# Expert weight streaming: separate load semaphores and release points for the gate/up part and the down part of each weight slot

A Trainium2 kernel in raw Bass, reviewed for correctness before it was run.

## The reference

~~~python
import math
import jax
import jax.numpy as jnp
from jax import lax
import numpy as np
D_MODEL = 1024
BATCH = 1
SEQ = 512
DEPTH = 1
N_HEADS_A = 8
HEAD_DIM = 64
Q_RANK = 256
KV_RANK = 128
N_IDX_HEADS = 8
IDX_DIM = 64
TOPK_MAX = 256
Q_BLOCK = 128
REL_BUCKETS = 32
REL_MAX_DIST = 128
CONV_CH = 256
CONV_WIDTH = 3
N_MEM = 256
N_MEM_HEADS = 4
MIX_A = N_HEADS_A * HEAD_DIM
MIX_C = N_MEM_HEADS * HEAD_DIM
MIX_WIDTH = MIX_A + CONV_CH + MIX_C
IN_SIZES = (Q_RANK, KV_RANK, IDX_DIM, N_IDX_HEADS, CONV_CH, CONV_CH, CONV_CH, MIX_C)
IN_COLS = Q_RANK + KV_RANK + IDX_DIM + N_IDX_HEADS + 3 * CONV_CH + MIX_C
N_EXPERTS = 64
N_GROUPS = 8
TOPK_GROUPS = 4
TOP_K = 8
D_EXPERT = 256
ROUTED_SCALE = 2.5
MOE_BLOCK = 256
ALPHA = (2.0 * DEPTH) ** 0.25
BETA = (8.0 * DEPTH) ** -0.25
LN_EPS = 1e-5
RMS_EPS = 1e-6
kernel_name = 'hybrid_dsa_shortconv_memxattn_moe_deepnorm'
def layer_norm(x, g, b):
    xf = x.astype(jnp.float32)
    mu = jnp.mean(xf, axis=-1, keepdims=True)
    var = jnp.mean(jnp.square(xf - mu), axis=-1, keepdims=True)
    return ((xf - mu) * lax.rsqrt(var + LN_EPS) * g.astype(jnp.float32) + b.astype(jnp.float32)).astype(x.dtype)
def rms_norm(x, g):
    xf = x.astype(jnp.float32)
    return (xf * lax.rsqrt(jnp.mean(jnp.square(xf), axis=-1, keepdims=True) + RMS_EPS) * g.astype(jnp.float32)).astype(x.dtype)
def t5_bucket(rel):
    n = jnp.maximum(rel, 0)
    max_exact = REL_BUCKETS // 2
    nf = jnp.maximum(n.astype(jnp.float32), 1.0)
    large = max_exact + (jnp.log(nf / max_exact) / math.log(REL_MAX_DIST / max_exact) * (REL_BUCKETS - max_exact)).astype(jnp.int32)
    large = jnp.minimum(large, REL_BUCKETS - 1)
    return jnp.where(n < max_exact, n, large)
def swiglu(h, wg, wu, wd):
    return (jax.nn.silu(h @ wg) * (h @ wu)) @ wd
def dsa_attention(c_q, c_kv, k_idx, idx_w, w_uq, w_uk, w_uv, w_qidx, rel_bias):
    B, S, _ = c_q.shape
    k_sel = min(TOPK_MAX, S // 4)
    nb = S // Q_BLOCK
    q = jnp.einsum('bsr,rhd->bshd', c_q, w_uq)
    q_lat = jnp.einsum('bshd,chd->bshc', q, w_uk) * (HEAD_DIM ** -0.5)
    q_idx = jnp.einsum('bsr,rhd->bshd', c_q, w_qidx)
    idx_w = idx_w * (N_IDX_HEADS ** -0.5 * IDX_DIM ** -0.5)
    kpos = jnp.arange(S)
    def blocks(a):
        return a.reshape((B, nb, Q_BLOCK) + a.shape[2:]).swapaxes(0, 1)
    def attend_block(args):
        ql, qi, wi, start = args
        qpos = start + jnp.arange(Q_BLOCK)
        dots = jnp.einsum('bqhd,bsd->bqhs', qi, k_idx).astype(jnp.float32)
        score = jnp.einsum('bqhs,bqh->bqs', jax.nn.relu(dots), wi.astype(jnp.float32))
        score = jnp.where(kpos[None, None, :] <= qpos[None, :, None], score, -jnp.inf)
        _, sel = lax.top_k(score, k_sel)
        kv_sel = jax.vmap(lambda c, i: c[i])(c_kv, sel)
        rel = qpos[None, :, None] - sel
        bias = jnp.moveaxis(rel_bias[t5_bucket(rel)], -1, -2)
        logits = jnp.einsum('bqhc,bqkc->bqhk', ql, kv_sel).astype(jnp.float32) + bias.astype(jnp.float32)
        logits = jnp.where((rel >= 0)[:, :, None, :], logits, -jnp.inf)
        p = jax.nn.softmax(logits, axis=-1).astype(kv_sel.dtype)
        return jnp.einsum('bqhk,bqkc->bqhc', p, kv_sel)
    starts = jnp.arange(nb, dtype=jnp.int32) * Q_BLOCK
    o_lat = lax.map(attend_block, (blocks(q_lat), blocks(q_idx), blocks(idx_w), starts))
    o_lat = o_lat.swapaxes(0, 1).reshape(B, S, N_HEADS_A, KV_RANK)
    o = jnp.einsum('bshc,chd->bshd', o_lat, w_uv)
    return o.reshape(B, S, MIX_A)
def short_conv(b_gate, c_gate, h, conv_w):
    S = h.shape[1]
    u = c_gate * h
    u_pad = jnp.pad(u, ((0, 0), (CONV_WIDTH - 1, 0), (0, 0)))
    y = conv_w[0] * u_pad[:, 0:S]
    for j in range(1, CONV_WIDTH):
        y = y + conv_w[j] * u_pad[:, j:j + S]
    return b_gate * y
def memory_attention(q_in, mem, w_mem_k, w_mem_v):
    B, S, _ = q_in.shape
    q = q_in.reshape(B, S, N_MEM_HEADS, HEAD_DIM)
    k = (mem @ w_mem_k).reshape(B, -1, N_MEM_HEADS, HEAD_DIM)
    v = (mem @ w_mem_v).reshape(B, -1, N_MEM_HEADS, HEAD_DIM)
    logits = jnp.einsum('bshd,bmhd->bhsm', q, k).astype(jnp.float32) * (HEAD_DIM ** -0.5)
    p = jax.nn.softmax(logits, axis=-1).astype(v.dtype)
    return jnp.einsum('bhsm,bmhd->bshd', p, v).reshape(B, S, MIX_C)
def route(xt, w_router, router_bias):
    T = xt.shape[0]
    s = jax.nn.sigmoid(xt.astype(jnp.float32) @ w_router.astype(jnp.float32))
    s_choice = s + router_bias.astype(jnp.float32)
    grp = s_choice.reshape(T, N_GROUPS, N_EXPERTS // N_GROUPS)
    grp_score = jnp.sum(lax.top_k(grp, 2)[0], axis=-1)
    _, gidx = lax.top_k(grp_score, TOPK_GROUPS)
    gmask = jnp.any(gidx[..., None] == jnp.arange(N_GROUPS), axis=-2)
    emask = jnp.repeat(gmask, N_EXPERTS // N_GROUPS, axis=-1)
    _, top_idx = lax.top_k(jnp.where(emask, s_choice, -jnp.inf), TOP_K)
    top_s = jnp.take_along_axis(s, top_idx, axis=-1)
    top_w = top_s / jnp.sum(top_s, axis=-1, keepdims=True) * ROUTED_SCALE
    return top_idx, top_w
def routed_experts(xt, top_idx, top_w, w_gate, w_up, w_down):
    T, D = xt.shape
    n_slots = T * TOP_K
    flat_e = top_idx.reshape(-1)
    order = jnp.argsort(flat_e)
    sorted_e = flat_e[order]
    counts = jnp.bincount(flat_e, length=N_EXPERTS)
    padded = (counts + MOE_BLOCK - 1) // MOE_BLOCK * MOE_BLOCK
    pad_end = jnp.cumsum(padded)
    pad_start = pad_end - padded
    grp_start = jnp.cumsum(counts) - counts
    dest = pad_start[sorted_e] + (jnp.arange(n_slots) - grp_start[sorted_e])
    n_blocks = -(-n_slots // MOE_BLOCK) + N_EXPERTS
    n_rows = n_blocks * MOE_BLOCK
    row_tok = jnp.full((n_rows,), T, jnp.int32).at[dest].set((order // TOP_K).astype(jnp.int32))
    row_w = jnp.zeros((n_rows,), xt.dtype).at[dest].set(top_w.reshape(-1)[order])
    block_e = jnp.minimum(jnp.searchsorted(pad_end, jnp.arange(n_blocks) * MOE_BLOCK, side='right'), N_EXPERTS - 1)
    xt_pad = jnp.concatenate([xt, jnp.zeros((1, D), xt.dtype)], axis=0)
    def expert_block(acc, blk):
        tok, wt, e = blk
        y = swiglu(xt_pad[tok], w_gate[e], w_up[e], w_down[e]) * wt[:, None]
        return acc.at[tok].add(y), None
    acc, _ = lax.scan(expert_block, jnp.zeros((T + 1, D), xt.dtype),
                      (row_tok.reshape(n_blocks, MOE_BLOCK), row_w.reshape(n_blocks, MOE_BLOCK), block_e))
    return acc[:T]
def moe_ffn(x, w_router, router_bias, w_e_gate, w_e_up, w_e_down, w_s_gate, w_s_up, w_s_down):
    B, S, D = x.shape
    xt = x.reshape(B * S, D)
    top_idx, top_w = route(xt, w_router, router_bias)
    routed = routed_experts(xt, top_idx, top_w.astype(xt.dtype), w_e_gate, w_e_up, w_e_down)
    shared = swiglu(xt, w_s_gate, w_s_up, w_s_down)
    return (routed + shared).reshape(B, S, D)
def hybrid_layer(x, mem, w_in, q_norm_g, kv_norm_g, w_uq, w_uk, w_uv, w_qidx, rel_bias, conv_w,
                 w_mem_k, w_mem_v, w_out, ln1_g, ln1_b, w_router, router_bias, w_e_gate, w_e_up,
                 w_e_down, w_s_gate, w_s_up, w_s_down, ln2_g, ln2_b):
    proj = x @ w_in
    c_q, c_kv, k_idx, idx_w, g_b, g_c, h_conv, q_mem = jnp.split(proj, np.cumsum(IN_SIZES)[:-1], axis=-1)
    c_q = rms_norm(c_q, q_norm_g)
    c_kv = rms_norm(c_kv, kv_norm_g)
    y_a = dsa_attention(c_q, c_kv, k_idx, idx_w, w_uq, w_uk, w_uv, w_qidx, rel_bias)
    y_b = short_conv(g_b, g_c, h_conv, conv_w)
    y_c = memory_attention(q_mem, mem, w_mem_k, w_mem_v)
    mix = jnp.concatenate([y_a, y_b, y_c], axis=-1) @ w_out
    x = layer_norm(ALPHA * x + mix, ln1_g, ln1_b)
    ffn = moe_ffn(x, w_router, router_bias, w_e_gate, w_e_up, w_e_down, w_s_gate, w_s_up, w_s_down)
    return layer_norm(ALPHA * x + ffn, ln2_g, ln2_b)
def setup_inputs(seed: int = 0) -> dict:
    key = jax.random.key(seed)
    ks = iter(jax.random.split(key, 32))
    L = DEPTH
    def nrm(shape, fan_in, scale=1.0):
        return jax.random.normal(next(ks), shape, jnp.float32) * (scale * fan_in ** -0.5)
    def gain(shape):
        return 1.0 + 0.05 * jax.random.normal(next(ks), shape, jnp.float32)
    def small(shape, s):
        return s * jax.random.normal(next(ks), shape, jnp.float32)
    return {
        'x': jax.random.normal(next(ks), (BATCH, SEQ, D_MODEL), jnp.float32),
        'mem': jax.random.normal(next(ks), (BATCH, N_MEM, D_MODEL), jnp.float32),
        'w_in': nrm((L, D_MODEL, IN_COLS), D_MODEL),
        'q_norm_g': gain((L, Q_RANK)),
        'kv_norm_g': gain((L, KV_RANK)),
        'w_uq': nrm((L, Q_RANK, N_HEADS_A, HEAD_DIM), Q_RANK),
        'w_uk': nrm((L, KV_RANK, N_HEADS_A, HEAD_DIM), KV_RANK),
        'w_uv': nrm((L, KV_RANK, N_HEADS_A, HEAD_DIM), KV_RANK, BETA),
        'w_qidx': nrm((L, Q_RANK, N_IDX_HEADS, IDX_DIM), Q_RANK),
        'rel_bias': small((REL_BUCKETS, N_HEADS_A), 0.5),
        'conv_w': nrm((L, CONV_WIDTH, CONV_CH), CONV_WIDTH),
        'w_mem_k': nrm((L, D_MODEL, MIX_C), D_MODEL),
        'w_mem_v': nrm((L, D_MODEL, MIX_C), D_MODEL, BETA),
        'w_out': nrm((L, MIX_WIDTH, D_MODEL), MIX_WIDTH, BETA),
        'ln1_g': gain((L, D_MODEL)),
        'ln1_b': small((L, D_MODEL), 0.02),
        'w_router': nrm((L, D_MODEL, N_EXPERTS), D_MODEL),
        'router_bias': small((L, N_EXPERTS), 0.01),
        'w_e_gate': nrm((L, N_EXPERTS, D_MODEL, D_EXPERT), D_MODEL),
        'w_e_up': nrm((L, N_EXPERTS, D_MODEL, D_EXPERT), D_MODEL),
        'w_e_down': nrm((L, N_EXPERTS, D_EXPERT, D_MODEL), D_EXPERT, BETA),
        'w_s_gate': nrm((L, D_MODEL, D_EXPERT), D_MODEL),
        'w_s_up': nrm((L, D_MODEL, D_EXPERT), D_MODEL),
        'w_s_down': nrm((L, D_EXPERT, D_MODEL), D_EXPERT, BETA),
        'ln2_g': gain((L, D_MODEL)),
        'ln2_b': small((L, D_MODEL), 0.02),
    }
def reference(x, mem, w_in, q_norm_g, kv_norm_g, w_uq, w_uk, w_uv, w_qidx, rel_bias, conv_w,
              w_mem_k, w_mem_v, w_out, ln1_g, ln1_b, w_router, router_bias, w_e_gate, w_e_up,
              w_e_down, w_s_gate, w_s_up, w_s_down, ln2_g, ln2_b):
    for l in range(DEPTH):
        x = hybrid_layer(x, mem, w_in[l], q_norm_g[l], kv_norm_g[l], w_uq[l], w_uk[l], w_uv[l], w_qidx[l],
                         rel_bias, conv_w[l], w_mem_k[l], w_mem_v[l], w_out[l], ln1_g[l], ln1_b[l],
                         w_router[l], router_bias[l], w_e_gate[l], w_e_up[l], w_e_down[l],
                         w_s_gate[l], w_s_up[l], w_s_down[l], ln2_g[l], ln2_b[l])
    return x
_drawn_inputs = setup_inputs
def setup_inputs(seed=0):
    import zlib
    import numpy as np
    out = dict(_drawn_inputs(seed))
    spreads = {}
    factors = {'kv_norm_g': 3.637, 'ln2_b': 2.812}
    for name, (base, spread) in spreads.items():
        noise = np.random.default_rng([zlib.crc32(name.encode()), seed]).standard_normal(out[name].shape)
        drawn = base * np.exp(spread * noise) if base else spread * noise
        out[name] = jnp.asarray(drawn.astype(out[name].dtype))
    for name, factor in factors.items():
        out[name] = (out[name] * factor).astype(out[name].dtype)
    return out
~~~

## The kernel before

This version passed the check below.

Parts that the change does not touch are left out, as marked.

~~~python
import math
from contextlib import ExitStack
import concourse.bass as bass
import numpy as np
from concourse import mybir
F32 = mybir.dt.float32
BF16 = mybir.dt.bfloat16
F32R = mybir.dt.float32r
U32 = mybir.dt.uint32
I32 = mybir.dt.int32
ALU = mybir.AluOpType
ACT = mybir.ActivationFunctionType
AX = mybir.AxisListType
P = 128
T, D = 512, 1024
TB = T // P
DK = D // P
M = 256
MB = M // P
QR, KVR, IDX, NI = 256, 128, 64, 8
H, HD = 8, 64
CC = 256
MH = 4
TOKEN_COLS = QR + KVR + IDX + NI
CHAN_COLS = 3 * CC + MH * HD
IN_COLS = TOKEN_COLS + CHAN_COLS
TOPK = min(256, T // 4)
BUCKETS, MAX_DIST = 32, 128
E, G, TOPG, TOPE = 64, 8, 4, 8
EG = E // G
FE = 256
CAP = 96
ROUNDS = -(-T // CAP)
SLOTS = 4
AHEAD = 4
UNROLL = 8
SKEW = 640
ALPHA = 2.0 ** 0.25
LN_EPS, RMS_EPS = 1e-5, 1e-6
NEG = -3.0e38
TAKEN = -3.3e38
MIDWAY = -3.2e38
FAR = float(1 << 20)
HALF = T // 2
COLS = 5
KB = 1024
BASE = 16512
RING = 4
QBS = (3, 2, 1)
UNITS = [(q, g) for q in (1, 2, 3, 0) for g in range(2)]
FILLS_S = (
# ... lines 52 to 66 left out
FILLS_V = (
# ... lines 68 to 77 left out
NO_S = {f: n for n, f in enumerate(FILLS_S)}
NO_V = {f: n for n, f in enumerate(FILLS_V)}
# ... lines 80 to 90 left out
def build(nc, ctx, a, out):
    def at(name, kb, *shape, dt=F32):
        return nc.alloc_sbuf_tensor_at(name, [P, *shape], dt, offset=BASE + int(kb * KB))
    def sem(name):
        return ctx.enter_context(nc.semaphore(name))
    def dram(name, *shape):
        return nc.dram_tensor(name, shape, F32, kind="Internal").ap()
# ... lines 98 to 111 left out
    X = at("X", 96, TB, D)
# ... lines 113 to 121 left out
    B = at("B", 128, H, T)
# ... lines 123 to 165 left out
    W = [at(f"W{s}", 24 * s, 24 * KB // 4) for s in range(SLOTS)]
# ... lines 167 to 175 left out
    wd_hi = [at(f"wd_hi{i}", 96 + 8 * i, 2, D, dt=F32R) for i in range(2)]
    wd_lo = [at(f"wd_lo{s}", 24 * s + 16, 2, D, dt=F32R) for s in range(SLOTS)]
    sh_sg = at("sh_sg", 168, FE)
    sh_h = at("sh_h", 196.5, TB, FE)
    sh_hT = at("sh_hT", 200.5, 2, 2, P)
    sg_r = at("sg_r", 171, TB, E)
    sc = at("sc", 172, TB, E)
    rb = at("rb", 173, E)
    g8 = at("g8", 173.25, TB, G, 8)
    gs = at("gs", 174.25, TB, G)
    gtop = at("gtop", 174.375, TB, 8)
    gidx = at("gidx", 174.5, TB, 8, dt=U32)
    gif = at("gif", 174.625, TB, 8)
    gcmp = at("gcmp", 175, TB, G, TOPG)
    gmask = at("gmask", 175.5, TB, G)
    etop = at("etop", 175.625, TB, 8)
    cand = at("cand", 176, TB, E)
    taken = at("taken", 177, TB, E)
    wts = at("wts", 178, TB, E)
    wsum = at("wsum", 179, TB)
    wrec = at("wrec", 179.03125, TB)
    posm = at("posm", 179.5, TB, E)
    tri = at("tri", 190.5, P, dt=BF16)
    ones = at("ones", 190.75, P, dt=BF16)
    took = at("took", 191, TB, E, dt=BF16)
    iota_c = at("iota_c", 191.5, CAP)
    tok = at("tok", 192, TB)
    giota = at("giota", 192.0625, G)
    cnt = at("cnt", 192.125, 1)
    cnt_i = at("cnt_i", 192.15625, 1, dt=I32)
    idx_u = at("idx_u", 181.75, UNROLL, dt=U32)
    w_slot = at("w_slot", 182, UNROLL)
    tab = at("tab", 192.5, TB, E, COLS, dt=BF16)
    rest = at("rest", 186.5, TB, E)
    yr = [at(f"yr{i}", 48 + 16 * i, TB, D) for i in range(2)]
    g2 = at("g2", 168, D)
    b2 = at("b2", 152, D)
    bn2 = at("bn2", 173.5, TB, 2, 6)
    mv2 = at("mv2", 173.75, TB, 2)
    rstd2 = at("rstd2", 173.875, TB)
    shift2 = at("shift2", 173.90625, TB)
    bias_dram = dram("bias_rows", H, SKEW)
    x1_dram = dram("x1_rows", T, D)
    y_dram = [dram(f"y_rows{i}", T, D) for i in range(2)]
    bank = [ctx.enter_context(nc.psum_tensor(f"bank{i}", [P, 512], F32)) for i in range(8)]
    s_filled, s_emptied = sem("s_filled"), sem("s_emptied")
    v_filled, v_emptied = sem("v_filled"), sem("v_emptied")
    loaded = {n: sem(f"loaded_{n}") for n in (
        "x0", "x1", "x2", "x3", "w_tok", "w_chan", "mem", "wmk", "wmv", "uq", "qi", "uk", "uv", "bucket",
        "rel", "gq", "gkv", "cw", "bias", "w_out", "g1", "b1", "rt", "rb", "sh", "g2", "b2")}
    y_cleared = sem("y_cleared")
    bias_stored, x1_stored = sem("bias_stored"), sem("x1_stored")
    constants = sem("constants")
    squares = sem("squares")
    normed = sem("normed")
    scored = sem("scored")
    chosen = sem("chosen")
    x_hi, x_lo = sem("x_hi"), sem("x_lo")
    chan_his, chan_los = sem("chan_his"), sem("chan_los")
    mem_maxed, mem_normed = sem("mem_maxed"), sem("mem_normed")
    mem_exp = sem("mem_exp")
    conv = sem("conv")
    soft = sem("soft")
    att_exp = sem("att_exp")
    ln1 = sem("ln1")
    root1 = sem("root1")
    routed = sem("routed")
    tables = sem("tables")
    sh_silu = sem("sh_silu")
    w_loaded = [sem(f"w_loaded{s}") for s in range(SLOTS)]
    oh_made = sem("oh_made")
    idx_summed = sem("idx_summed")
    idx_made = sem("idx_made")
    pool_turns = sem("pool_turns")
    xg_clear = sem("xg_clear")
    gathered = [sem(f"gathered{i}") for i in range(4)]
    scattered = [sem(f"scattered{i}") for i in range(2)]
    xgT_summed = sem("xgT_summed")
    xgT_s, xgT_v = sem("xgT_s"), sem("xgT_v")
    gu_summed = sem("gu_summed")
    silu_made = sem("silu_made")
    h_made = sem("h_made")
    hT_summed = sem("hT_summed")
    hi_made, lo_made = sem("hi_made"), sem("lo_made")
    hT_padded = sem("hT_padded")
    hT_hi_made, hT_lo_made = sem("hT_hi_made"), sem("hT_lo_made")
    down_summed = sem("down_summed")
    y_s, y_v = sem("y_s"), sem("y_v")
    over = {n: sem(f"over_{n}") for n in (
        "shift", "w", "oh", "idxp", "idx", "gat", "xgTp", "xgTs", "xgTv", "gu", "silu", "h", "hTp", "hT", "dn", "ys", "yv", "sc")}
    rows_loaded = [[sem(f"rows_loaded{i}_{b}") for b in range(TB)] for i in range(2)]
    first_sum = sem("first_sum")
    other_sums = sem("other_sums")
    stats2 = sem("stats2")
    root2 = sem("root2")
    inverse2 = sem("inverse2")
    centred = sem("centred")
    gained = sem("gained")
    finished, finished_last = sem("finished"), sem("finished_last")
    stored = sem("stored")
    def fill_s(pe, f):
        n = NO_S[f]
        if n >= RING:
            pe.wait_ge(s_emptied, n - RING + 1)
        return bank[n % RING]
    def fill_v(pe, f):
        n = NO_V[f]
        if n >= RING:
            pe.wait_ge(v_emptied, n - RING + 1)
        return bank[RING + n % RING]
    def full_s(act, f):
        act.wait_ge(s_filled, NO_S[f] + 1)
        return bank[NO_S[f] % RING]
    def full_v(dve, f):
        dve.wait_ge(v_filled, NO_V[f] + 1)
        return bank[RING + NO_V[f] % RING]
    def emptied_s(eng, f):
        eng.wait_ge(s_emptied, NO_S[f] + 1)
    def emptied_v(eng, f):
        eng.wait_ge(v_emptied, NO_V[f] + 1)
    def wait_dma(eng, name, n=1):
        eng.wait_ge(loaded[name], 16 * n)
    NORMED = 2 + 1 + 2 * TB
    def scores_until(q, h):
        return QBS.index(q) * (NI + 1) + h + 1
    def chosen_after(r, phase, n):
        return (2 * r + phase) * len(QBS) + n + 1
    CONV = 7
    UNIT = 4 + 1 + 1 + 4
    units = UNITS
    def att_steps(i, n):
        if n <= 5:
            return 5 * (i + 1) + (UNIT - 5) * max(i - 1, 0) - 5 + n
        return 5 * min(i + 2, len(units)) + (UNIT - 5) * i + n - 5
    LN = 2 + 1 + 1 + 1 + 2
    def weights(slot):
        return slot[:, 0:4096].rearrange("p (g k f) -> p g k f", g=2, k=DK), slot[:, 4096:6144].rearrange("p (k n) -> p k n", k=2)
    sh_gu, sh_d = weights(sh_w)
    Wgu, Wd = zip(*[weights(w) for w in W])
    w_rows = lambda ap: ap.rearrange("(p k) n -> p k n", p=P)
    STATS = 1 + 2 + 1 + 1
    TAKEN_STEP = 1 + G + 1 + 1 + 1 + 1 + 1 + 1 + 1 + 1 + 1 + 1 + 1 + 1
    ROUTE = TAKEN_STEP + 1 + 3 + 3 + 5
    def slots4(b):
        return b[:, :].rearrange("p (k c) -> p k c", k=4)[:, :, 0:CAP]
    def slot_weight(buf):
        return w_slot[0:CAP, buf:buf + 1]
    def y_free(e, n):
        return (e - (n % 2)) * 8
    def run_experts(eng, step):
        for e in range(AHEAD):
            step(e, e, first=e == 0)
        with eng.Fori(0, (E - 2 * AHEAD) // UNROLL) as i:
            for n in range(AHEAD, AHEAD + UNROLL):
                step(i * UNROLL + n, n)
        for e in range(E - AHEAD, E):
            step(e, e % UNROLL, last=e == E - 1)
    block = ctx.enter_context(nc.Block())
    @block.sync
    def _(sp):
        x_rows = a["x"][0].rearrange("(b p) d -> p b d", p=P)
        win = w_rows(a["w_in"][0])
        for b in range(TB):
            if b == 2:
                sp.dma_start(w_in[:, :, 0:TOKEN_COLS], win[:, :, 0:TOKEN_COLS]).then_inc(loaded["w_tok"], 16)
            sp.dma_start(X[:, b, :], x_rows[:, b, :]).then_inc(loaded[f"x{b}"], 16)
        sp.dma_start(mem_sb[:, :, :], a["mem"][0].rearrange("(b p) d -> p b d", p=P)).then_inc(loaded["mem"], 16)
        sp.dma_start(wmk[:, :, :], w_rows(a["w_mem_k"][0])).then_inc(loaded["wmk"], 16)
        sp.dma_start(wmv[:, :, :], w_rows(a["w_mem_v"][0])).then_inc(loaded["wmv"], 16)
        for k in range(0, DK, 2):
            sp.dma_start(w_in[:, k:k + 2, TOKEN_COLS:], win[:, k:k + 2, TOKEN_COLS:]).then_inc(loaded["w_chan"], 16)
        wait_dma(sp, "bias")
        sp.wait_ge(s_filled, NO_S["gb", 1] + 1)
        sp.dma_start(w_out[:, :, :], a["w_out"][0].rearrange("(k p) n -> p k n", p=P)).then_inc(loaded["w_out"], 16)
        for name, dst, src in (("g1", g1, a["ln1_g"]), ("b1", b1, a["ln1_b"])):
            sp.dma_start(dst[:, :], src[0].partition_broadcast(P)).then_inc(loaded[name], 16)
        sp.dma_start(w_rt[:, :, :], w_rows(a["w_router"][0])).then_inc(loaded["rt"], 16)
        sp.wait_ge(s_filled, NO_S[("ol", *UNITS[-1])] + 1)
        sp.dma_start(sh_gu[:, 0, :, :], w_rows(a["w_s_gate"][0])).then_inc(loaded["sh"], 16)
        sp.dma_start(sh_gu[:, 1, :, :], w_rows(a["w_s_up"][0])).then_inc(loaded["sh"], 16)
        sp.dma_start(sh_d, w_rows(a["w_s_down"][0])).then_inc(loaded["sh"], 16)
        sp.dma_start(rb[:, :], a["router_bias"][0].partition_broadcast(P)).then_inc(loaded["rb"], 16)
        def row(t, e):
            return t[0][bass.ds(e, 1)].rearrange("e r n -> (e r) n")
        def load_e(e, s, done):
            sp.dma_start(Wgu[s][:, 0, :, :], w_rows(row(a["w_e_gate"], e))).then_inc(done, 16)
            sp.dma_start(Wgu[s][:, 1, :, :], w_rows(row(a["w_e_up"], e))).then_inc(done, 16)
            sp.dma_start(Wd[s], w_rows(row(a["w_e_down"], e))).then_inc(done, 16)
        sp.wait_ge(s_filled, NO_S["ya", 3] + 1)
        load_e(0, 2, w_loaded[2])
        load_e(1, 3, w_loaded[3])
        x1_rows = x1_dram.rearrange("(b p) d -> p b d", p=P)
        for b in range(TB):
            sp.wait_ge(ln1, LN * (b + 1))
            sp.dma_start(x1_rows[:, b, :], X[:, b, :]).then_inc(x1_stored, 16)
        sp.wait_ge(s_filled, NO_S["rt", TB - 1] + 1)
        load_e(2, 0, w_loaded[0])
        load_e(3, 1, w_loaded[1])
        sp.wait_ge(v_filled, NO_V["yd", TB - 1, 1] + 1)
        for name, dst, src in (("g2", g2, a["ln2_g"]), ("b2", b2, a["ln2_b"])):
            sp.dma_start(dst[:, :], src[0].partition_broadcast(P)).then_inc(loaded[name], 16)
        with sp.Fori(1, E // SLOTS) as i:
            for n in range(SLOTS):
                sp.wait_ge(down_summed, (i * SLOTS + (n + 1 - SLOTS)) * 2)
                load_e(i * SLOTS + n, (n + 2) % SLOTS, w_loaded[(n + 2) % SLOTS])
        def load_rows(i, b):
            sp.dma_start(yr[i][:, b, :], y_dram[i][b * P:(b + 1) * P, :]).then_inc(rows_loaded[i][b], 16)
        sp.wait_ge(scattered[0], 16 * (E // 2))
        load_rows(0, 0)
        sp.wait_ge(scattered[1], 16 * (E // 2))
        sp.wait_ge(over["shift"], 1)
        most = sp.value_load(cnt_i[0:1, 0:1], min_val=0, max_val=T)
        with sp.If(most > CAP):
            with sp.Fori(1, ROUNDS) as r:
                with sp.Fori(0, E) as e:
                    n = (r - 1) * E + e
                    sp.wait_ge(over["oh"], n + 1)
                    load_e(e, 0, over["w"])
            sp.wait_ge(over["sc"], 16 * (ROUNDS - 1) * E)
        load_rows(1, 0)
        for b in range(1, TB):
            load_rows(0, b)
            load_rows(1, b)
        out_rows = out[0].rearrange("(b p) d -> p b d", p=P)
        for b in range(TB):
            if b < TB - 1:
                sp.wait_ge(finished, b + 1)
            else:
                sp.wait_ge(finished_last, 1)
            sp.dma_start(out_rows[:, b, :], sh_acc[:, b, :]).then_inc(stored, 16)
        sp.wait_ge(stored, 16 * TB)
    @block.gpsimd
    def _(pool):
        pool.memset(ident[:, :], 0.0).then_inc(constants, 1)
        pool.memset(causal[:, :], 0.0).then_inc(constants, 1)
        pool.wait_ge(constants, 2)
        pool.affine_select(out=ident[:, :], in_=ident[:, :], compare_op=ALU.not_equal, fill=1.0,
                           base=0, pattern=[[-1, P]], channel_multiplier=1).then_inc(constants, 1)
        pool.affine_select(out=causal[:, :], in_=causal[:, :], compare_op=ALU.is_ge, fill=NEG,
                           base=0, pattern=[[-1, P]], channel_multiplier=1).then_inc(constants, 1)
        emptied_v(pool, ("bias", 1))
        pool.dma_start(bias_dram, rv[0:H, :]).then_inc(bias_stored, 16)
        pool.memset(zeros[:, :], 0.0).then_inc(constants, 1)
        pool.wait_ge(constants, 5)
        wait_dma(pool, "w_chan", DK // 2)
        for i in range(2):
            for b in range(TB):
                pool.dma_start(y_dram[i][b * P:(b + 1) * P, :].rearrange("p (j c) -> p j c", j=4),
                               zeros[:, :].unsqueeze(1).to_broadcast([P, 4, 256])).then_inc(y_cleared, 16)
        for k in range(DK // 2):
            pool.wait_ge(x_hi, k + 1)
            ks = slice(2 * k, 2 * k + 2)
            pool.tensor_tensor(xT_lo[:, ks, :], xT[:, ks, :], xT_hi[:, ks, :], ALU.subtract).then_inc(x_lo, 1)
        for k in range(DK):
            pool.wait_ge(chan_his, k + 1)
            pool.tensor_tensor(w_in_lo[:, k, TOKEN_COLS:], w_in[:, k, TOKEN_COLS:], chan_hi[:, k, :], ALU.subtract).then_inc(chan_los, 1)
        wait_dma(pool, "cw", 6)
        for c in range(2):
            emptied_s(pool, ("hc", c))
            pool.memset(u[:, c, 0:2], 0.0)
            pool.tensor_tensor(u[:, c, 2:], u[:, c, 2:], gcT[:, c, :], ALU.mult).then_inc(conv, 1)
            pool.wait_ge(conv, CONV * c + 1)
            pool.tensor_scalar(cv[:, c, :], u[:, c, 0:T], cw[:, c, 0:1], None, ALU.mult).then_inc(conv, 1)
            for j in (1, 2):
                if j == 2:
                    pool.wait_ge(conv, CONV * c + 4)
                pool.tensor_scalar(gcT[:, c, :], u[:, c, j:j + T], cw[:, c, j:j + 1], None, ALU.mult).then_inc(conv, 1)
                pool.wait_ge(conv, CONV * c + 2 * j + 1)
                pool.tensor_tensor(cv[:, c, :], cv[:, c, :], gcT[:, c, :], ALU.add).then_inc(conv, 1)
            pool.wait_ge(conv, CONV * c + 6)
            emptied_s(pool, ("gb", c))
            if c == 0:
                pool.wait_ge(scored, scores_until(QBS[-1], NI - 1))
            pool.tensor_tensor(mixT[:, 4 + c, :], cv[:, c, :], gbT[:, c, :], ALU.mult).then_inc(conv, 1)
        pool.wait_ge(bias_stored, 16)
        pool.wait_ge(s_filled, NO_S["gb", 1] + 1)
        skewed = bass.AP(bias_dram.tensor, 0, [[1, P], [SKEW, H], [1, T]])
        pool.dma_start(B[:, :, :], skewed).then_inc(loaded["bias"], 16)
        pool.wait_ge(s_filled, NO_S[("ol", *UNITS[-1])] + 1)
        pool.memset(ones[:, :], 1.0).then_inc(tables, 1)
        pool.memset(tri[:, :], 1.0).then_inc(tables, 1)
# ... lines 457 to 467 left out
        last_token = pool.to_reg(T - 1)
        def gather(buf, ibuf, done):
            pool.sem_inc(pool_turns, 1)
            pool.indirect_dma_start(out=xg[buf][0:CAP, :], out_offset=None, in_=x1_dram[:, :],
                                    in_offset=bass.IndirectOffsetOnAxis(ap=idx_u[0:CAP, ibuf:ibuf + 1], axis=0),
                                    bounds_check=last_token, oob_is_err=False).then_inc(done, 16)
        def scatter(buf, ibuf, done):
            pool.sem_inc(pool_turns, 1)
            pool.indirect_dma_start(out=y_dram[buf][:, :], out_offset=bass.IndirectOffsetOnAxis(ap=idx_u[0:CAP, ibuf:ibuf + 1], axis=0),
                                    in_=y[buf][0:CAP, :], in_offset=None, bounds_check=last_token, oob_is_err=False,
                                    compute_op=ALU.add).then_inc(done, 16)
        def gather_e(e, n):
            if isinstance(e, int) and e < AHEAD:
# ... lines 481 to 528 left out
    def _(act):
# ... lines 530 to 585 left out
        CHUNK_EVERY = 3
# ... lines 587 to 626 left out
            w = (q + 1) * P
            act.wait_ge(soft, att_steps(i, 5))
            for h in range(4):
                act.activation(lg[i % 3][:, h, 0:w], lg[i % 3][:, h, 0:w], ACT.Exp, bias=amax[:, i, h:h + 1],
                               accum_out=asum[:, i, h:h + 1]).then_inc(att_exp, 1)
        def latent_out(q, g):
            empty(("ol", q, g), olT[:, 4 * g:4 * g + 4, q * P:(q + 1) * P], view=four)
        att_exps(0)
        mem_output(0)
        mem_output(1)
        for i, (q, g) in enumerate(units):
            if i + 1 < len(units):
                att_exps(i + 1)
            if i == 0:
                act.wait_ge(conv, 2 * CONV)
            for s in range(q + 1):
                if i >= 2:
                    act.wait_ge(s_filled, NO_S[("ol", *units[i - 2])] + 1)
                empty(("pT", q, g, s), pT[i % 2][:, s, :])
            if i:
                latent_out(*units[i - 1])
        latent_out(*units[-1])
        for m in range(4):
            empty(("ya", m), mixT[:, m, :])
        def ln_root(b):
            act.wait_ge(ln1, LN * b + 4)
            act.activation(rstd[:, b:b + 1], rstd[:, b:b + 1], ACT.Sqrt).then_inc(root1, 1)
        def scores_of(b):
            empty(("x1T", b, 0), x1T[:, 0:4, b * P:(b + 1) * P], view=four)
            bk = full_s(act, ("rt", b))
            act.activation(sg_r[:, b, :], bk[:, 0:E], ACT.Sigmoid).then_inc(s_emptied, 1)
        def shared_silu(b):
            act.wait_ge(v_filled, NO_V["gu", b] + 1)
            if b:
                emptied_v(act, ("gu", b - 1))
            act.activation(sh_sg[:, :], bank[RING + NO_V["gu", b] % RING][:, 0:FE], ACT.Silu).then_inc(sh_silu, 1)
        def shared_hT(b):
            bk = full_s(act, ("shT", b))
            if b >= 2:
                act.wait_ge(v_filled, NO_V["yd", b - 2, 1] + 1)
            act.activation(sh_hT[:, b % 2, :, :], bk[:, 0:2 * P].rearrange("p (k t) -> p k t", k=2), ACT.Copy).then_inc(s_emptied, 1)
        for b in range(TB):
            ln_root(b)
            if b + 1 < TB:
                scores_of(b)
        shared_silu(0)
        shared_silu(1)
        scores_of(TB - 1)
        shared_hT(0)
        shared_silu(2)
        shared_hT(1)
        shared_silu(3)
        shared_hT(2)
        shared_hT(3)
        def finish_y(e, n, first=False):
            act.wait_ge(down_summed, e * 2 + 1)
            if not first:
                act.wait_ge(scattered[n % 2], y_free(e, n))
            act.activation(y[n % 2][0:CAP, 0:512], bank[5][0:CAP, :], ACT.Copy, scale=slot_weight(n % UNROLL)).then_inc(y_s, 1)
        def transpose_x(e, n):
            act.wait_ge(xgT_summed, e * 2 + 1)
            act.activation(xgT[n % 2][:, 0:4, :], slots4(bank[2]), ACT.Copy).then_inc(xgT_s, 1)
        def expert(e, n, first=False, last=False):
            act.wait_ge(w_loaded[(n + 2) % SLOTS], (e - n % SLOTS) * 12 + 48)
            if isinstance(e, int) and e < 2:
                emptied_v(act, ("yd", TB - 1, 1))
            else:
                act.wait_ge(down_summed, e * 2 - 2)
            act.activation(wd_hi[n % 2][:, :, :], Wd[(n + 2) % SLOTS], ACT.Copy).then_inc(hi_made, 1)
            act.wait_ge(gu_summed, e + 1)
            if not first:
                act.wait_ge(h_made, e)
            act.activation(sg[0:CAP, :], bank[0][0:CAP, 0:FE], ACT.Silu).then_inc(silu_made, 1)
            if not last:
                transpose_x(e + 1, n + 1)
            if not first:
                finish_y(e - 1, n - 1, first=isinstance(e, int) and e - 1 < 2)
            act.wait_ge(hT_summed, e + 1)
            if first:
                act.wait_ge(hT_padded, 2)
            else:
                act.wait_ge(down_summed, e * 2)
            act.activation(hT_hi[:, :, 0:CAP], slots4(bank[4])[:, 0:2, :], ACT.Copy).then_inc(hT_hi_made, 1)
        transpose_x(0, 0)
        run_experts(act, expert)
        finish_y(E - 1, E - 1)
        act.wait_ge(over["shift"], 1)
        most = act.value_load(cnt_i[0:1, 0:1], min_val=0, max_val=T)
        with act.If(most > CAP):
            with act.Fori(0, (ROUNDS - 1) * E) as n:
                act.wait_ge(over["xgTp"], n * 2 + 1)
                act.activation(xgT[0][:, 0:4, :], slots4(bank[2]), ACT.Copy).then_inc(over["xgTs"], 1)
                act.wait_ge(over["gu"], n + 1)
                act.activation(sg[0:CAP, :], bank[0][0:CAP, 0:FE], ACT.Silu).then_inc(over["silu"], 1)
                act.wait_ge(over["hTp"], n + 1)
                act.activation(hT[:, :, :], slots4(bank[4])[:, 0:2, :], ACT.Copy).then_inc(over["hT"], 1)
                act.wait_ge(over["dn"], n * 2 + 1)
                act.activation(y[1][0:CAP, 0:512], bank[5][0:CAP, :], ACT.Copy, scale=slot_weight(0)).then_inc(over["ys"], 1)
        for b in range(TB):
            act.wait_ge(stats2, STATS * (b + 1))
            act.activation(rstd2[:, b:b + 1], rstd2[:, b:b + 1], ACT.Sqrt).then_inc(root2, 1)
            act.wait_ge(inverse2, 2 * (b + 1))
            act.activation(sh_acc[:, b, :], sh_acc[:, b, :], ACT.Identity, scale=rstd2[:, b:b + 1],
                           bias=shift2[:, b:b + 1]).then_inc(centred, 1)
    @block.vector
    def _(dve):
        def empty(f, dst, view=None):
            b = full_v(dve, f)
            dve.tensor_copy(dst, view(b) if view else b[:, :]).then_inc(v_emptied, 1)
        def layer_norm(src, dst, stats, mean_var, r, gain, bias, done, start, root, roots):
            for c in range(2):
                dve.bn_stats(stats[:, c, :], src[:, c * 512:(c + 1) * 512]).then_inc(done, 1)
            dve.wait_ge(done, start + 2)
            dve.bn_aggr(mean_var, stats).then_inc(done, 1)
            dve.wait_ge(done, start + 3)
            dve.tensor_scalar(r, mean_var[:, 1:2], LN_EPS, None, ALU.add).then_inc(done, 1)
            dve.wait_ge(root, roots)
            dve.reciprocal(r, r).then_inc(done, 1)
            dve.wait_ge(done, start + 5)
            dve.scalar_tensor_tensor(src, src, mean_var[:, 0:1], gain, ALU.subtract, ALU.mult).then_inc(done, 1)
            dve.wait_ge(done, start + 6)
            dve.scalar_tensor_tensor(dst, src, r, bias, ALU.mult, ALU.add).then_inc(done, 1)
        empty(("bias", 0), rv[0:H, 0:512], view=lambda b: b[0:H, :])
        empty(("bias", 1), rv[0:H, 512:SKEW], view=lambda b: b[0:H, 0:SKEW - 512])
        four = lambda b: b[:, :].rearrange("p (k t) -> p k t", k=4)
        def x_half(b):
            empty(("xT", b, 1), xT[:, 4:8, b * P:(b + 1) * P], view=four)
# ... lines 754 to 941 left out
        def shared_add(b):
            for j in range(2):
                bk = full_v(dve, ("yd", b, j))
                dve.scalar_tensor_tensor(sh_acc[:, b, j * 512:(j + 1) * 512], X[:, b, j * 512:(j + 1) * 512], ALPHA, bk[:, :],
                                         ALU.mult, ALU.add).then_inc(v_emptied, 1)
        def slots_of(e, dst, done):
            dve.tensor_tensor(dst[:, :, :], iota_c[:, :].unsqueeze(1).to_broadcast([P, TB, CAP]),
                              posm[:, :, bass.ds(e, 1)].to_broadcast([P, TB, CAP]), ALU.is_equal).then_inc(done, 1)
        def weight_of(row, buf):
            return dve.reduce_sum(slot_weight(buf), row[:, 2:COLS], AX.X)
# ... lines 952 to 992 left out
        for b in range(1, TB):
            shared_add(b)
        def indices(buf, done):
            weight_of(bank[1][0:CAP, 0:COLS], buf).then_inc(done, 1)
            index_of(bank[1][0:CAP, 0:COLS], buf).then_inc(done, 1)
        def finish_y(e, n, first=False):
            dve.wait_ge(down_summed, e * 2 + 2)
# ... lines 1000 to 1012 left out
        def expert(e, n, first=False, last=False):
# ... lines 1014 to 1016 left out
            dve.wait_ge(hi_made, e + 1)
            s = (n + 2) % SLOTS
            dve.tensor_tensor(wd_lo[s][:, :, :], Wd[s], wd_hi[n % 2][:, :, :], ALU.subtract).then_inc(lo_made, 1)
            dve.wait_ge(silu_made, e + 1)
# ... lines 1021 to 1093 left out
    def _(pe):
# ... lines 1095 to 1275 left out
            router_logits(b - 1)
        wait_dma(pe, "sh", 3)
        shared_up(0)
        shared_up(1)
        x1_transposed(TB - 1)
        router_logits(TB - 1)
        shared_turned(0)
        shared_up(2)
        shared_down(0)
        pe.wait_ge(routed, ROUTE * (TB - 1) + TAKEN_STEP)
        bk = fill_v(pe, ("pos",))
        for b in range(TB):
            last = summed(bk[:, b * E:(b + 1) * E], [(ones[:, :], took[:, k, :]) for k in range(b)] + [(tri[:, :], took[:, b, :])])
        last.then_inc(v_filled, 1)
        summed(fill_v(pe, ("cnt",))[:, 0:E], [(ones[:, :], took[:, k, :]) for k in range(TB)]).then_inc(v_filled, 1)
        shared_turned(1)
        shared_up(3)
        pe.wait_ge(oh_made, AHEAD)
        bk = fill_v(pe, ("slots",))
        for e in range(AHEAD):
            last = slot_table(bk[0:CAP, COLS * e:COLS * (e + 1)], e, e)
        last.then_inc(v_filled, 1)
        shared_down(1)
        shared_turned(2)
        shared_turned(3)
        shared_down(2)
        shared_down(3)
        pe.wait_ge(s_emptied, len(FILLS_S))
        pe.wait_ge(v_emptied, len(FILLS_V))
        def tokens(buf, done):
            cols = xg[buf][0:CAP, :].rearrange("p (c k) -> p k c", k=DK)
            transposes(bank[2], [cols[:, k, :] for k in range(4)]).then_inc(done, 1)
            transposes(bank[3], [cols[:, k, :] for k in range(4, 8)]).then_inc(done, 1)
        h_cols = h_sb[0:CAP, :].rearrange("p (c k) -> p k c", k=2)
        def down(s, done):
            for j in range(2):
                summed(bank[5 + j][0:CAP, :], [(hT[:, k, :], Wd[s][:, k, j * 512:(j + 1) * 512]) for k in range(2)]).then_inc(done, 1)
        def tokens_e(e, n):
            pe.wait_ge(gathered[n % 4], (e - n % 4) * 4 + 16)
            if not (isinstance(e, int) and e == 0):
                pe.wait_ge(xgT_s, e)
                pe.wait_ge(xgT_v, e)
            tokens(n % 4, xgT_summed)
        def down_e(e, n, first=False):
            pe.wait_ge(lo_made, e + 1)
            pe.wait_ge(hT_lo_made, e + 1)
            if not first:
                pe.wait_ge(y_s, e)
                pe.wait_ge(y_v, e)
            s = (n + 2) % SLOTS
            for j in range(2):
                cols = slice(j * 512, (j + 1) * 512)
                summed(bank[5 + j][:, :], [pair for k in range(2) for pair in (
                    (hT_hi[:, k, :], wd_hi[n % 2][:, k, cols]), (hT_hi[:, k, :], wd_lo[s][:, k, cols]),
                    (hT_lo[:, k, :], wd_hi[n % 2][:, k, cols]))]).then_inc(down_summed, 1)
        def table_e(e, n, first=False):
            pe.wait_ge(oh_made, e + 1)
            if not first:
                pe.wait_ge(idx_made, (e - AHEAD) * 2)
            slot_table(bank[1][0:CAP, 0:COLS], e, n % AHEAD).then_inc(idx_summed, 1)
        def expert(e, n, first=False, last=False):
            tail = isinstance(e, int) and e >= E - AHEAD
            s = (n + 2) % SLOTS
            pe.wait_ge(w_loaded[s], (e - n % SLOTS) * 12 + 48)
            pe.wait_ge(xgT_s, e + 1)
            pe.wait_ge(xgT_v, e + 1)
            if not first:
                pe.wait_ge(h_made, e)
            gate_up(bank[0][0:CAP, :], xgT[n % 2], Wgu[s]).then_inc(gu_summed, 1)
            if not last:
                tokens_e(e + 1, n + 1)
            if not first:
                down_e(e - 1, n - 1, first=isinstance(e, int) and e == 1)
            if not tail:
                table_e(e + AHEAD, n + AHEAD, first=first)
            pe.wait_ge(h_made, e + 1)
            if not first:
                pe.wait_ge(hT_lo_made, e)
            transposes(bank[4], [h_cols[:, k, :] for k in range(2)]).then_inc(hT_summed, 1)
        tokens_e(0, 0)
        run_experts(pe, expert)
        down_e(E - 1, SLOTS - 1)
        pe.wait_ge(over["shift"], 1)
        most = pe.value_load(cnt_i[0:1, 0:1], min_val=0, max_val=T)
        with pe.If(most > CAP):
            with pe.Fori(1, ROUNDS) as r:
                with pe.Fori(0, E) as e:
                    n = (r - 1) * E + e
                    pe.wait_ge(over["oh"], n + 1)
                    slot_table(bank[1][0:CAP, 0:COLS], e, 0).then_inc(over["idxp"], 1)
                    pe.wait_ge(over["gat"], n * 16 + 16)
                    tokens(0, over["xgTp"])
                    pe.wait_ge(over["xgTs"], n + 1)
                    pe.wait_ge(over["xgTv"], n + 1)
                    pe.wait_ge(over["w"], n * 48 + 48)
                    gate_up(bank[0][0:CAP, :], xgT[0], Wgu[0]).then_inc(over["gu"], 1)
                    pe.wait_ge(over["h"], n + 1)
                    transposes(bank[4], [h_cols[:, k, :] for k in range(2)]).then_inc(over["hTp"], 1)
                    pe.wait_ge(over["hT"], n + 1)
                    down(0, over["dn"])
NAMES = ("x", "mem", "w_in", "q_norm_g", "kv_norm_g", "w_uq", "w_uk", "w_uv", "w_qidx", "rel_bias", "conv_w",
         "w_mem_k", "w_mem_v", "w_out", "ln1_g", "ln1_b", "w_router", "router_bias", "w_e_gate", "w_e_up",
         "w_e_down", "w_s_gate", "w_s_up", "w_s_down", "ln2_g", "ln2_b")
def kernel(**inputs):
    import concourse.bacc as bacc
    from concourse.bass_utils import run_bass_kernel_spmd
    nc = bacc.Bacc("TRN2", target_bir_lowering=False, num_devices=1)
    given = {n: np.ascontiguousarray(inputs[n]) for n in NAMES}
    given["buckets"] = bucket_table()
    arrays = {f"in_{n}": v for n, v in given.items()}
    aps = {n: nc.dram_tensor(f"in_{n}", v.shape, mybir.dt.from_np(v.dtype), kind="ExternalInput").ap() for n, v in given.items()}
    out = nc.dram_tensor("out_0", (1, T, D), F32, kind="ExternalOutput").ap()
    layer_kernel(nc, aps, out)
    r = run_bass_kernel_spmd(nc, [arrays], core_ids=[0])
    return r.results[0]["out_0"]
~~~

## The change

The four expert weight slots were refilled as a whole, only after the down projection of the slot's previous expert had finished. The change splits each refill in two. The gate and up matrices are fetched as soon as the previous expert's gate/up product is summed, and the down matrix is fetched once its down product is summed. Each part gets its own per-slot semaphore, so TensorE waits only for gate/up and ScalarE waits only for the down matrix that it rounds.

~~~diff
--- before.py
+++ after.py
@@ -241,9 +241,10 @@
     root1 = sem("root1")
     routed = sem("routed")
     tables = sem("tables")
     sh_silu = sem("sh_silu")
-    w_loaded = [sem(f"w_loaded{s}") for s in range(SLOTS)]
+    gu_loaded = [sem(f"gu_loaded{s}") for s in range(SLOTS)]
+    d_loaded = [sem(f"d_loaded{s}") for s in range(SLOTS)]
     oh_made = sem("oh_made")
     idx_summed = sem("idx_summed")
     idx_made = sem("idx_made")
     pool_turns = sem("pool_turns")
@@ -356,29 +357,37 @@
         sp.dma_start(sh_d, w_rows(a["w_s_down"][0])).then_inc(loaded["sh"], 16)
         sp.dma_start(rb[:, :], a["router_bias"][0].partition_broadcast(P)).then_inc(loaded["rb"], 16)
         def row(t, e):
             return t[0][bass.ds(e, 1)].rearrange("e r n -> (e r) n")
-        def load_e(e, s, done):
+        def load_gu(e, s, done):
             sp.dma_start(Wgu[s][:, 0, :, :], w_rows(row(a["w_e_gate"], e))).then_inc(done, 16)
             sp.dma_start(Wgu[s][:, 1, :, :], w_rows(row(a["w_e_up"], e))).then_inc(done, 16)
+        def load_d(e, s, done):
             sp.dma_start(Wd[s], w_rows(row(a["w_e_down"], e))).then_inc(done, 16)
+        def load_first(e):
+            s = (e + 2) % SLOTS
+            load_gu(e, s, gu_loaded[s])
+            load_d(e, s, d_loaded[s])
         sp.wait_ge(s_filled, NO_S["ya", 3] + 1)
-        load_e(0, 2, w_loaded[2])
-        load_e(1, 3, w_loaded[3])
+        load_first(0)
+        load_first(1)
         x1_rows = x1_dram.rearrange("(b p) d -> p b d", p=P)
         for b in range(TB):
             sp.wait_ge(ln1, LN * (b + 1))
             sp.dma_start(x1_rows[:, b, :], X[:, b, :]).then_inc(x1_stored, 16)
         sp.wait_ge(s_filled, NO_S["rt", TB - 1] + 1)
-        load_e(2, 0, w_loaded[0])
-        load_e(3, 1, w_loaded[1])
+        load_first(2)
+        load_first(3)
         sp.wait_ge(v_filled, NO_V["yd", TB - 1, 1] + 1)
         for name, dst, src in (("g2", g2, a["ln2_g"]), ("b2", b2, a["ln2_b"])):
             sp.dma_start(dst[:, :], src[0].partition_broadcast(P)).then_inc(loaded[name], 16)
         with sp.Fori(1, E // SLOTS) as i:
             for n in range(SLOTS):
+                s = (n + 2) % SLOTS
+                sp.wait_ge(gu_summed, i * SLOTS + (n + 1 - SLOTS))
+                load_gu(i * SLOTS + n, s, gu_loaded[s])
                 sp.wait_ge(down_summed, (i * SLOTS + (n + 1 - SLOTS)) * 2)
-                load_e(i * SLOTS + n, (n + 2) % SLOTS, w_loaded[(n + 2) % SLOTS])
+                load_d(i * SLOTS + n, s, d_loaded[s])
         def load_rows(i, b):
             sp.dma_start(yr[i][:, b, :], y_dram[i][b * P:(b + 1) * P, :]).then_inc(rows_loaded[i][b], 16)
         sp.wait_ge(scattered[0], 16 * (E // 2))
         load_rows(0, 0)
@@ -389,9 +398,10 @@
             with sp.Fori(1, ROUNDS) as r:
                 with sp.Fori(0, E) as e:
                     n = (r - 1) * E + e
                     sp.wait_ge(over["oh"], n + 1)
-                    load_e(e, 0, over["w"])
+                    load_gu(e, 0, over["w"])
+                    load_d(e, 0, over["w"])
             sp.wait_ge(over["sc"], 16 * (ROUNDS - 1) * E)
         load_rows(1, 0)
         for b in range(1, TB):
             load_rows(0, b)
@@ -686,9 +696,9 @@
         def transpose_x(e, n):
             act.wait_ge(xgT_summed, e * 2 + 1)
             act.activation(xgT[n % 2][:, 0:4, :], slots4(bank[2]), ACT.Copy).then_inc(xgT_s, 1)
         def expert(e, n, first=False, last=False):
-            act.wait_ge(w_loaded[(n + 2) % SLOTS], (e - n % SLOTS) * 12 + 48)
+            act.wait_ge(d_loaded[(n + 2) % SLOTS], (e - n % SLOTS) * 4 + 16)
             if isinstance(e, int) and e < 2:
                 emptied_v(act, ("yd", TB - 1, 1))
             else:
                 act.wait_ge(down_summed, e * 2 - 2)
@@ -1335,9 +1345,9 @@
             slot_table(bank[1][0:CAP, 0:COLS], e, n % AHEAD).then_inc(idx_summed, 1)
         def expert(e, n, first=False, last=False):
             tail = isinstance(e, int) and e >= E - AHEAD
             s = (n + 2) % SLOTS
-            pe.wait_ge(w_loaded[s], (e - n % SLOTS) * 12 + 48)
+            pe.wait_ge(gu_loaded[s], (e - n % SLOTS) * 8 + 32)
             pe.wait_ge(xgT_s, e + 1)
             pe.wait_ge(xgT_v, e + 1)
             if not first:
                 pe.wait_ge(h_made, e)
~~~

## The check

The check is the build for the chip, then a run in the instruction-level simulator with its race detector on. The run must end, and the outputs must be finite and agree with the reference within bounds. The ways it can end:

A. it passes
B. a data race: two accesses to the same memory (SBUF, PSUM or DRAM) that nothing orders, a PSUM bank conflict among them
C. a semaphore race: a wait that different increments can meet, or an increment or clear that is not ordered with a wait and can change what the wait sees
D. deadlock or hang: instructions wait on each other for ever, whether the build finds the cycle, the simulator stops, or the run times out
E. NaN or inf turns up in an output or on the way
F. wrong values: finite, but they differ from the reference by more than the check allows
G. a read of memory that was never written or still holds another tile's data, or an access out of bounds
H. the build refuses the kernel: no space, an operand or instruction that the hardware rules do not allow, or a check of the builder such as low-precision accumulation
I. the chip stops the program with an error

## The review, before the run

**Slot contents.** `W[s]` is 24 KB. `weights` gives columns 0:4096 (16 KB) to `Wgu[s]` and 4096:6144 (8 KB) to `Wd[s]`. `wd_lo[s]` sits at `24 * s + 16`, exactly on `Wd[s]`, so DVE subtracts in place. The two parts are disjoint, so refilling gate/up cannot touch `wd_lo[s]` while the down product still reads it.

**Gate/up reuse, the riskiest place.** In the expert loop the only visible reader of `Wgu[s]` is PE's `gate_up(bank[0][0:CAP, :], xgT[n % 2], Wgu[s]).then_inc(gu_summed, 1)`. Expert e reuses the slot of e-4. SP waits for `i * SLOTS + (n + 1 - SLOTS)`, which is e-3, the count after expert e-4's product. For e=4 that is 1 and for e=63 it is 60.

The increment must sit on the last matmul of the product. `gate_up` is not shown, but ScalarE already relies on the same increment before reading `bank[0]`. The Trainium skill's TensorE page says matmuls complete in program order, so earlier reads of the slot are also done.

**Down reuse.** `load_d` still waits for `down_summed` at (e-3)*2, two increments per expert. That count follows ScalarE's read (`hi_made`), DVE's in-place write (`lo_made`) and PE's reads of `wd_lo`.

**Who still waits for what.**
- PE no longer waits for the down DMA directly. `down_e` waits `lo_made`, DVE waits `hi_made`, and ScalarE waits `d_loaded`, so the chain is closed.
- ScalarE no longer waits for gate/up, which it never reads.
- DVE reads `Wd[s]` only after `dve.wait_ge(hi_made, e + 1)`.

**Semaphore counts.**
- `gu_loaded[s]` receives 2 × 16 per trip. The wait is `(e - n % SLOTS) * 8 + 32`: 32 for e=0, 64 for e=4, 512 for e=60, which is 16 trips × 32.
- `d_loaded[s]` receives 16 per trip. The wait is `* 4 + 16`: 16, 32, and 256 for e=60.
- In the rolled loop, `n % SLOTS` is right because `UNROLL` is a multiple of 4.

**Semaphore races.** The Trainium skill's DMA page warns that overlapping transfers on one semaphore can satisfy a wait early. Here gate and up share one, but the wait needs both full counts. The next pair on that semaphore is issued only after `gu_summed`, which follows PE's wait. The next `d_loaded` increments follow ScalarE's wait through `down_summed`. Keeping ScalarE on a joint semaphore would have been dangerous, because early gate/up increments could have met its wait. The split avoids that. `gu_summed` has PE as its only visible incrementer.

**First fills.** `load_first` uses `(e + 2) % SLOTS`, giving 0→2, 1→3, 2→0 and 3→1, as before. The guards on `ya` and `rt` are unchanged.

**Deadlock.** SP's order is gu(e), d(e), gu(e+1). The d wait is the old wait. The gu wait is weaker than the old one, since PE issues gate/up of e-4 before its down product. `load_d(e)` needs the down product of e-4, which PE runs in trip e-3 without needing anything loaded for expert e. No cycle arises.

**Tail and overflow.** `yr` covers 48–80 KB, on slots 2 and 3, and is still loaded after the `scattered` waits that follow experts 60 and 61. In the overflow rounds both helpers add to `over["w"]`, so 48 per trip still meets `n * 48 + 48`. Slot 0's last expert is 62, finished before `scattered[0]` reaches 512.

**Build.** Four semaphores are added, bringing the named ones to about 124, against the 256 on the core, of which some are reserved. The one new dynamic wait has the same form as the old, without the doubling. No visible use of `w_loaded` or `load_e` remains; a leftover in an omitted line would stop the build.

**Numerics.** Operands, matmul order and PSUM banks are unchanged.

**Least trust:** the early `load_gu` release on `gu_summed`, since `gate_up`'s body is not shown.

A 91%, B 3%, C 2%, D 1%, E 0.5%, F 0.5%, G 0.5%, H 1%, I 0.5%.

Forecast: A.

## The result

The version passed the check.

## Why

The check passed, which fits the ordering that can be read from the code. The change moves one set of writes earlier, the gate/up refill, and splits one semaphore family into two.

**Disjoint bytes.** `weights` puts gate/up in columns 0:4096 (16 KB) and down in 4096:6144 (8 KB). `wd_lo[s]` starts at `24 * s + 16`, exactly on the down part. While the down product of expert e-4 still reads `wd_lo[s]`, an early gate/up refill for expert e writes other bytes. Had `wd_lo` been laid over the gate/up part, `load_gu` could have overwritten it in use.

**Early release of gate/up.** SP waits `sp.wait_ge(gu_summed, i * SLOTS + (n + 1 - SLOTS))`. For e=4 that is 1, for e=63 it is 60: always e-3, the count once expert e-4's product is done. PE raises it with `gate_up(...).then_inc(gu_summed, 1)`. At e=4 a threshold one lower would be 0, and the DMA could have written the slot before expert 0's gate/up product had read it; for later e, SP's program order, described next, would still have held the DMA back.

SP's program order limits how early this is. Before `load_gu(e)`, SP has passed the `down_summed` wait of e-1, which needs expert e-5's down product. PE issues that in trip e-4, after `gate_up` of e-4. So inside the loop, after its first step, the gate/up wait is already met when SP reaches it.

**Down refill.** The wait `(i * SLOTS + (n + 1 - SLOTS)) * 2` is the old one. Behind it stands a chain: ScalarE waits `d_loaded` and raises `hi_made`, DVE waits that and raises `lo_made`, and `down_e` waits `lo_made` before raising `down_summed`. PE may therefore drop its direct wait for the down matrix. Taking `gu_summed` for this wait as well would have allowed a write over `Wd[s]` and `wd_lo[s]` before the down product.

**Counts.** `gu_loaded[s]` gains 32 per use of the slot. PE's `* 8 + 32` gives 32, 64, and 512 at e=60. `d_loaded[s]` gains 16, and ScalarE's `* 4 + 16` gives 16, 32, and 256 at e=60. Keeping `* 12 + 48` on either would have asked for more than ever arrives.

**Semaphore order.** The next increments of `gu_loaded[s]` need `gu_summed`, which follows PE's wait. Those of `d_loaded[s]` need `down_summed`, which follows ScalarE's wait through the chain. One joint semaphore would not have held with PE waiting for gate and up alone. ScalarE's wait for down could then still be open when increments of the next gate/up pair arrive, and a value of 32 could not tell PE whether gate and up had both landed.

**Progress.** The only added wait on SP is met no later than the old one. PE's down product of e-4 needs nothing loaded for e.

**Not settled.** `gate_up`'s body and parts of DVE's loop are left out. The pass agrees with `gu_summed` rising only at the end of the product, but the text does not show it. No slip named here was run, and no time was measured. Whether the check's inputs reach the overflow rounds is not shown; there the two helpers add the same 48 to `over["w"]` per trip.

## On a chip

The pass does not show whether the earlier gate/up loads shorten the run on a chip; nothing shown measures that. The release of the slot rests on the semaphore rising at matmul completion, which the Trainium skill's page "PSUM — Partial Sum Buffer" gives as the rule for increments attached to the producing instruction. A chip run was not made.

## The review in hindsight

The forecast was right. The deciding step was to name the readers of each part of a slot separately: `gate_up` alone, among the visible lines, for `Wgu[s]`, and ScalarE, then DVE, then PE for `Wd[s]`. Each part was then tied to the counts that SP, PE and ScalarE wait for, with numbers at both ends of the loop (1 and 60; 32, 64, 512; 16, 32, 256). The review also explained why two semaphore families were needed and did not stop at matching totals.

It put least trust in `gu_summed`, the one new release point, and said that `gate_up`'s body was not shown. It supported the point with ScalarE's existing dependence on the same increment before reading `bank[0]`. That was a fair use of visible evidence.

One thing could have been added. SP's program order and PE's trip order together mean that the new wait is already met when SP reaches it, for every step after the first in the loop. That gives a second ground for the riskiest place, independent of the threshold itself. No claim in the review was found wrong.

## What to carry to other kernels

When one buffer's refill is split so that a part can be released earlier, list the readers of each part and check that the new release count covers all of them, including in-place scratch laid over the buffer. Give each part its own semaphore where waits and refills can now overlap: the Trainium skill's page "DMA: Bandwidth & Descriptors" warns that transfers in flight on one semaphore can satisfy a wait early. Recompute each threshold at the first use, the second use and the last, and trace any engine that lost a direct wait through the chain that replaces it.
